# Clean-up of the two-block kernel: constants at the top, start-up loads and fills, the projection helpers, and token lists before the second block

A Trainium2 kernel in raw Bass, reviewed for correctness before it was run.

## The reference

~~~python
import jax, jax.numpy as jnp
from jax import lax
import numpy as np
D_MODEL = 1024
BATCH = 1
SEQ = 1024
DEPTH = 2
N_MIXERS = 2
PLE_DIM = 256
EPS = 1e-6
NEG_BIG = -1e30
A_HEADS = 16
A_KV_HEADS = 4
A_GROUP = A_HEADS // A_KV_HEADS
A_HEAD_DIM = D_MODEL // A_HEADS
A_WIDTH = A_HEADS * A_HEAD_DIM
A_KV_WIDTH = A_KV_HEADS * A_HEAD_DIM
A_IN = A_WIDTH + 2 * A_KV_WIDTH + A_WIDTH
WINDOW = 128
BLOCK = 128
B_HEADS = 16
B_NOPE = 64
B_ROPE = 32
B_VDIM = 64
B_WIDTH = B_HEADS * B_VDIM
Q_LORA = 384
KV_LORA = 256
B_IN = Q_LORA + KV_LORA + B_ROPE + B_WIDTH
ROPE_THETA = 10000.0
Q_BLOCK = 128
N_A = (DEPTH + 1) // 2
N_B = DEPTH // 2
def rms_norm(x, g):
    xf = x.astype(jnp.float32)
    y = xf * lax.rsqrt(jnp.mean(xf * xf, axis=-1, keepdims=True) + EPS)
    return (y * g.astype(jnp.float32)).astype(x.dtype)
def alibi_slopes(n):
    return 2.0 ** (-8.0 * jnp.arange(1, n + 1, dtype=jnp.float32) / n)
def rotate(x, cos, sin):
    half = x.shape[-1] // 2
    x1, x2 = x[..., :half], x[..., half:]
    return jnp.concatenate([x1 * cos - x2 * sin, x1 * sin + x2 * cos], axis=-1)
def windowed_gqa(u, w_in, sink, w_out):
    B_, S, _ = u.shape
    nb = S // BLOCK
    proj = u @ w_in
    q, k, v, z = jnp.split(proj, [A_WIDTH, A_WIDTH + A_KV_WIDTH, A_WIDTH + 2 * A_KV_WIDTH], axis=-1)
    q = q.reshape(B_, nb, BLOCK, A_KV_HEADS, A_GROUP, A_HEAD_DIM).swapaxes(0, 1)
    k = k.reshape(B_, S, A_KV_HEADS, A_HEAD_DIM)
    v = v.reshape(B_, S, A_KV_HEADS, A_HEAD_DIM)
    pad = ((0, 0), (BLOCK, BLOCK), (0, 0), (0, 0))
    kp = jnp.pad(k, pad)
    vp = jnp.pad(v, pad)
    scale = A_HEAD_DIM ** -0.5
    slopes = alibi_slopes(A_HEADS).reshape(A_KV_HEADS, A_GROUP)
    sink_l = sink.astype(jnp.float32).reshape(A_KV_HEADS, A_GROUP)
    qi = jnp.arange(BLOCK)
    kj = jnp.arange(3 * BLOCK)
    rel = (kj[None, :] - BLOCK) - qi[:, None]
    dist = jnp.abs(rel).astype(jnp.float32)
    in_window = jnp.abs(rel) <= WINDOW
    def block_fn(args):
        q_blk, b = args
        start = b * BLOCK
        k_blk = lax.dynamic_slice_in_dim(kp, start, 3 * BLOCK, axis=1)
        v_blk = lax.dynamic_slice_in_dim(vp, start, 3 * BLOCK, axis=1)
        s_pos = start - BLOCK + kj
        valid = in_window & ((s_pos >= 0) & (s_pos < S))[None, :]
        logits = jnp.einsum('bqkgd,bskd->bkgqs', q_blk, k_blk).astype(jnp.float32) * scale
        logits = logits - slopes[:, :, None, None] * dist
        logits = jnp.where(valid, logits, NEG_BIG)
        sink_col = jnp.broadcast_to(sink_l[None, :, :, None, None], logits.shape[:-1] + (1,))
        probs = jax.nn.softmax(jnp.concatenate([logits, sink_col], axis=-1), axis=-1)[..., :-1]
        return jnp.einsum('bkgqs,bskd->bqkgd', probs.astype(v_blk.dtype), v_blk)
    o = lax.map(block_fn, (q, jnp.arange(nb)))
    o = o.swapaxes(0, 1).reshape(B_, S, A_WIDTH)
    return (o * jax.nn.silu(z)) @ w_out
def mla(u, w_in, q_norm, w_qb, kv_norm, w_kvb, w_out):
    B_, S, _ = u.shape
    nb = S // Q_BLOCK
    proj = u @ w_in
    cq, ckv, k_rope, z = jnp.split(proj, [Q_LORA, Q_LORA + KV_LORA, Q_LORA + KV_LORA + B_ROPE], axis=-1)
    q = (rms_norm(cq, q_norm) @ w_qb).reshape(B_, S, B_HEADS, B_NOPE + B_ROPE)
    q_nope, q_rope = q[..., :B_NOPE], q[..., B_NOPE:]
    kv = (rms_norm(ckv, kv_norm) @ w_kvb).reshape(B_, S, B_HEADS, B_NOPE + B_VDIM)
    k_nope, v = kv[..., :B_NOPE], kv[..., B_NOPE:]
    half = B_ROPE // 2
    inv_freq = ROPE_THETA ** (-jnp.arange(half, dtype=jnp.float32) / half)
    ang = jnp.arange(S, dtype=jnp.float32)[:, None] * inv_freq[None, :]
    cos, sin = jnp.cos(ang).astype(u.dtype), jnp.sin(ang).astype(u.dtype)
    q_rope = rotate(q_rope, cos[:, None, :], sin[:, None, :])
    k_rope = rotate(k_rope, cos, sin)
    scale = (B_NOPE + B_ROPE) ** -0.5
    qn = q_nope.reshape(B_, nb, Q_BLOCK, B_HEADS, B_NOPE).swapaxes(0, 1)
    qr = q_rope.reshape(B_, nb, Q_BLOCK, B_HEADS, B_ROPE).swapaxes(0, 1)
    def block_fn(args):
        qn_b, qr_b = args
        logits = (jnp.einsum('bqhd,bshd->bhqs', qn_b, k_nope)
                  + jnp.einsum('bqhr,bsr->bhqs', qr_b, k_rope)).astype(jnp.float32) * scale
        probs = jax.nn.softmax(logits, axis=-1)
        return jnp.einsum('bhqs,bshd->bqhd', probs.astype(v.dtype), v)
    o = lax.map(block_fn, (qn, qr)).swapaxes(0, 1).reshape(B_, S, B_WIDTH)
    return (o * jax.nn.silu(z)) @ w_out
def first_inputs(seed: int = 0) -> dict:
    key = jax.random.key(seed)
    ks = jax.random.split(key, 18)
    f32 = jnp.float32
    nrm = lambda k, shape, s: jax.random.normal(k, shape, f32) * s
    gain = lambda k, shape: 1.0 + 0.05 * jax.random.normal(k, shape, f32)
    return {
        "x": jax.random.normal(ks[0], (BATCH, SEQ, D_MODEL), f32),
        "p": jax.random.normal(ks[1], (DEPTH, BATCH, SEQ, PLE_DIM), f32),
        "norm_g": gain(ks[2], (DEPTH, D_MODEL)),
        "a_w_in": nrm(ks[3], (N_A, D_MODEL, A_IN), D_MODEL ** -0.5),
        "a_sink": nrm(ks[4], (N_A, A_HEADS), 1.0),
        "a_w_out": nrm(ks[5], (N_A, A_WIDTH, D_MODEL), A_WIDTH ** -0.5),
        "b_w_in": nrm(ks[6], (N_B, D_MODEL, B_IN), D_MODEL ** -0.5),
        "b_q_norm": gain(ks[7], (N_B, Q_LORA)),
        "b_w_qb": nrm(ks[8], (N_B, Q_LORA, B_HEADS * (B_NOPE + B_ROPE)), Q_LORA ** -0.5),
        "b_kv_norm": gain(ks[9], (N_B, KV_LORA)),
        "b_w_kvb": nrm(ks[10], (N_B, KV_LORA, B_HEADS * (B_NOPE + B_VDIM)), KV_LORA ** -0.5),
        "b_w_out": nrm(ks[11], (N_B, B_WIDTH, D_MODEL), B_WIDTH ** -0.5),
        "ple_w": nrm(ks[12], (DEPTH, PLE_DIM, D_MODEL), PLE_DIM ** -0.5),
        "ple_norm_g": gain(ks[13], (DEPTH, D_MODEL)),
        "ple_w_gate": nrm(ks[14], (DEPTH, D_MODEL, D_MODEL), D_MODEL ** -0.5),
        "final_norm_g": gain(ks[15], (D_MODEL,)),
    }
def first_block(x, p, norm_g, a_w_in, a_sink, a_w_out, b_w_in, b_q_norm, b_w_qb,
              b_kv_norm, b_w_kvb, b_w_out, ple_w, ple_norm_g, ple_w_gate, final_norm_g):
    h = x
    for i in range(DEPTH):
        u = rms_norm(h, norm_g[i])
        j = i // N_MIXERS
        if i % N_MIXERS == 0:
            y = windowed_gqa(u, a_w_in[j], a_sink[j], a_w_out[j])
        else:
            y = mla(u, b_w_in[j], b_q_norm[j], b_w_qb[j], b_kv_norm[j], b_w_kvb[j], b_w_out[j])
        h = h + y
        gate = jax.nn.sigmoid(rms_norm(h, ple_norm_g[i]) @ ple_w_gate[i])
        h = h + (p[i] @ ple_w[i]) * gate
    return rms_norm(h, final_norm_g)
DEPTH_2 = 1
SSM_HEADDIM = 64
SSM_HEADS = 16
SSM_INNER = SSM_HEADS * SSM_HEADDIM
SSM_GROUPS = 2
SSM_HPG = SSM_HEADS // SSM_GROUPS
SSM_STATE = 64
CONV_K = 4
CHUNK = 128
CONV_DIM = SSM_INNER + 2 * SSM_GROUPS * SSM_STATE
ATT_HEADS = 8
ATT_HEADDIM = 128
ATT_INNER = ATT_HEADS * ATT_HEADDIM
N_BRANCHES = 2
IN_SPLITS = (SSM_INNER, CONV_DIM, SSM_HEADS, ATT_INNER, ATT_INNER, ATT_INNER, ATT_INNER, ATT_HEADS, N_BRANCHES * D_MODEL)
IN_COLS = int(sum(IN_SPLITS))
def _rmsnorm(x, w):
    xf = x.astype(jnp.float32)
    y = xf * lax.rsqrt(jnp.mean(xf * xf, axis=-1, keepdims=True) + EPS)
    return (y * w.astype(jnp.float32)).astype(x.dtype)
def _causal_depthwise_conv(u, w, b):
    ch = u.shape[-1]
    out = lax.conv_general_dilated(
        u, w[:, None, :].astype(u.dtype), window_strides=(1,), padding=[(CONV_K - 1, 0)],
        dimension_numbers=("NWC", "WIO", "NWC"), feature_group_count=ch)
    return out + b.astype(u.dtype)
def _ssd_branch(z, xbc, dt_raw, conv_w, conv_b, dt_bias, a_log, d_skip, ssm_norm_w):
    bsz, s, _ = xbc.shape
    g, r, p, n = SSM_GROUPS, SSM_HPG, SSM_HEADDIM, SSM_STATE
    nc = s // CHUNK
    xbc = jax.nn.silu(_causal_depthwise_conv(xbc, conv_w, conv_b))
    xs, bm, cm = jnp.split(xbc, [SSM_INNER, SSM_INNER + g * n], axis=-1)
    xs = xs.reshape(bsz, s, g, r, p)
    dt = jax.nn.softplus(dt_raw.astype(jnp.float32) + dt_bias.astype(jnp.float32)).reshape(bsz, s, g, r)
    a = dt * (-jnp.exp(a_log.astype(jnp.float32))).reshape(g, r)
    xdt = xs.astype(jnp.float32) * dt[..., None]
    xc = xdt.reshape(bsz, nc, CHUNK, g, r, p)
    bc = bm.astype(jnp.float32).reshape(bsz, nc, CHUNK, g, n)
    cc = cm.astype(jnp.float32).reshape(bsz, nc, CHUNK, g, n)
    ac = a.reshape(bsz, nc, CHUNK, g, r).transpose(0, 3, 4, 1, 2)
    a_cs = jnp.cumsum(ac, axis=-1)
    tril = jnp.tril(jnp.ones((CHUNK, CHUNK), dtype=bool))
    seg = a_cs[..., :, None] - a_cs[..., None, :]
    lmat = jnp.exp(jnp.where(tril, seg, -jnp.inf))
    cb = jnp.einsum("bclgn,bcsgn->bgcls", cc, bc)
    y_diag = jnp.einsum("bgrcls,bcsgrp->bclgrp", cb[:, :, None] * lmat, xc)
    decay_states = jnp.exp(a_cs[..., -1:] - a_cs)
    states = jnp.einsum("bclgn,bgrcl,bclgrp->bcgrpn", bc, decay_states, xc)
    states = jnp.concatenate([jnp.zeros_like(states[:, :1]), states], axis=1)
    cs = jnp.cumsum(jnp.pad(a_cs[..., -1], ((0, 0), (0, 0), (0, 0), (1, 0))), axis=-1)
    tril_c = jnp.tril(jnp.ones((nc + 1, nc + 1), dtype=bool))
    decay_chunk = jnp.exp(jnp.where(tril_c, cs[..., :, None] - cs[..., None, :], -jnp.inf))
    new_states = jnp.einsum("bgrzc,bcgrpn->bzgrpn", decay_chunk, states)
    prev_states = new_states[:, :-1]
    y_off = jnp.einsum("bclgn,bcgrpn,bgrcl->bclgrp", cc, prev_states, jnp.exp(a_cs))
    y = (y_diag + y_off).reshape(bsz, s, g, r, p) + d_skip.astype(jnp.float32).reshape(g, r)[..., None] * xs.astype(jnp.float32)
    y = y.reshape(bsz, s, SSM_INNER).astype(z.dtype)
    return _rmsnorm(y * jax.nn.silu(z), ssm_norm_w)
def _fox_branch(q, k, v, z, f_logit, b_f):
    bsz, s, _ = q.shape
    nb = s // Q_BLOCK
    q = q.reshape(bsz, s, ATT_HEADS, ATT_HEADDIM).transpose(0, 2, 1, 3)
    k = k.reshape(bsz, s, ATT_HEADS, ATT_HEADDIM).transpose(0, 2, 1, 3)
    v = v.reshape(bsz, s, ATT_HEADS, ATT_HEADDIM).transpose(0, 2, 1, 3)
    log_f = jax.nn.log_sigmoid(f_logit.astype(jnp.float32) + b_f.astype(jnp.float32))
    f_cum = jnp.cumsum(log_f, axis=1).transpose(0, 2, 1)
    scale = ATT_HEADDIM ** -0.5
    qb = q.reshape(bsz, ATT_HEADS, nb, Q_BLOCK, ATT_HEADDIM).transpose(2, 0, 1, 3, 4)
    fq = f_cum.reshape(bsz, ATT_HEADS, nb, Q_BLOCK).transpose(2, 0, 1, 3)
    qpos = jnp.arange(s, dtype=jnp.int32).reshape(nb, Q_BLOCK)
    kpos = jnp.arange(s, dtype=jnp.int32)
    def one_block(args):
        qi, fi, pi = args
        logits = jnp.einsum("bhqd,bhkd->bhqk", qi, k).astype(jnp.float32) * scale
        logits = logits + fi[..., :, None] - f_cum[..., None, :]
        logits = jnp.where(pi[:, None] >= kpos[None, :], logits, -jnp.inf)
        probs = jax.nn.softmax(logits, axis=-1).astype(v.dtype)
        return jnp.einsum("bhqk,bhkd->bhqd", probs, v)
    o = lax.map(one_block, (qb, fq, qpos))
    o = o.transpose(1, 0, 3, 2, 4).reshape(bsz, s, ATT_INNER)
    return o * jax.nn.silu(z)
def second_inputs(seed: int = 0) -> dict:
    key = jax.random.key(seed)
    ks = jax.random.split(key, 20)
    d = D_MODEL
    x = jax.random.normal(ks[0], (BATCH, SEQ, d), jnp.float32)
    c = jax.random.normal(ks[1], (BATCH, d), jnp.float32)
    w_ada = jax.random.normal(ks[2], (d, 3 * d), jnp.float32) * d ** -0.5 * 0.5
    b_ada = jax.random.normal(ks[3], (3 * d,), jnp.float32) * 0.01
    norm_w = 1.0 + 0.05 * jax.random.normal(ks[4], (d,), jnp.float32)
    w_in = jax.random.normal(ks[5], (d, IN_COLS), jnp.float32) * d ** -0.5
    conv_w = jax.random.normal(ks[6], (CONV_K, CONV_DIM), jnp.float32) * 0.5
    conv_b = jax.random.normal(ks[7], (CONV_DIM,), jnp.float32) * 0.02
    dt0 = jnp.exp(jax.random.uniform(ks[8], (SSM_HEADS,), jnp.float32, np.log(1e-3), np.log(1e-1)))
    dt_bias = dt0 + jnp.log(-jnp.expm1(-dt0))
    a_log = jnp.log(jax.random.uniform(ks[9], (SSM_HEADS,), jnp.float32, 1.0, 16.0))
    d_skip = 1.0 + 0.1 * jax.random.normal(ks[10], (SSM_HEADS,), jnp.float32)
    ssm_norm_w = 1.0 + 0.05 * jax.random.normal(ks[11], (SSM_INNER,), jnp.float32)
    b_f = jnp.linspace(1.0, 6.0, ATT_HEADS, dtype=jnp.float32) + 0.1 * jax.random.normal(ks[12], (ATT_HEADS,), jnp.float32)
    b_gate = jax.random.normal(ks[13], (N_BRANCHES * d,), jnp.float32) * 0.01
    w_proj_ssm = jax.random.normal(ks[14], (SSM_INNER, d), jnp.float32) * SSM_INNER ** -0.5
    w_proj_att = jax.random.normal(ks[15], (ATT_INNER, d), jnp.float32) * ATT_INNER ** -0.5
    w_out = jax.random.normal(ks[16], (d, d), jnp.float32) * d ** -0.5
    final_norm_w = 1.0 + 0.05 * jax.random.normal(ks[17], (d,), jnp.float32)
    return {"x": x, "c": c, "w_ada": w_ada, "b_ada": b_ada, "norm_w": norm_w, "w_in": w_in,
            "conv_w": conv_w, "conv_b": conv_b, "dt_bias": dt_bias, "a_log": a_log, "d_skip": d_skip,
            "ssm_norm_w": ssm_norm_w, "b_f": b_f, "b_gate": b_gate, "w_proj_ssm": w_proj_ssm,
            "w_proj_att": w_proj_att, "w_out": w_out, "final_norm_w": final_norm_w}
def second_block(x, c, w_ada, b_ada, norm_w, w_in, conv_w, conv_b, dt_bias, a_log, d_skip,
              ssm_norm_w, b_f, b_gate, w_proj_ssm, w_proj_att, w_out, final_norm_w):
    ada = jax.nn.silu(c) @ w_ada + b_ada
    shift, scale, gate = jnp.split(ada, 3, axis=-1)
    offsets = [int(o) for o in np.cumsum(IN_SPLITS)[:-1]]
    for _ in range(DEPTH_2):
        h = _rmsnorm(x, norm_w) * (1.0 + scale[:, None, :]) + shift[:, None, :]
        proj = jnp.einsum("bsd,de->bse", h, w_in)
        z_ssm, xbc, dt_raw, q, k, v, z_att, f_logit, g_logit = jnp.split(proj, offsets, axis=-1)
        y_ssm = _ssd_branch(z_ssm, xbc, dt_raw, conv_w, conv_b, dt_bias, a_log, d_skip, ssm_norm_w)
        y_att = _fox_branch(q, k, v, z_att, f_logit, b_f)
        g_ssm, g_att = jnp.split(jax.nn.sigmoid(g_logit + b_gate), N_BRANCHES, axis=-1)
        merged = g_ssm * jnp.einsum("bse,ed->bsd", y_ssm, w_proj_ssm) + g_att * jnp.einsum("bse,ed->bsd", y_att, w_proj_att)
        x = x + gate[:, None, :] * jnp.einsum("bsd,de->bse", merged, w_out)
    return _rmsnorm(x, final_norm_w)
def setup_inputs(seed=0):
    out = dict(first_inputs(seed))
    for name, value in second_inputs(seed + 1).items():
        if name != "x":
            out[name + "_2"] = value
    return out
def reference(
    x, p, norm_g, a_w_in, a_sink, a_w_out, b_w_in, b_q_norm, b_w_qb, b_kv_norm, b_w_kvb,
    b_w_out, ple_w, ple_norm_g, ple_w_gate, final_norm_g, c_2, w_ada_2, b_ada_2, norm_w_2,
    w_in_2, conv_w_2, conv_b_2, dt_bias_2, a_log_2, d_skip_2, ssm_norm_w_2, b_f_2, b_gate_2,
    w_proj_ssm_2, w_proj_att_2, w_out_2, final_norm_w_2,
):
    x = first_block(
        x, p, norm_g, a_w_in, a_sink, a_w_out, b_w_in, b_q_norm, b_w_qb, b_kv_norm, b_w_kvb,
        b_w_out, ple_w, ple_norm_g, ple_w_gate, final_norm_g,
    )
    return second_block(
        x, c_2, w_ada_2, b_ada_2, norm_w_2, w_in_2, conv_w_2, conv_b_2, dt_bias_2, a_log_2,
        d_skip_2, ssm_norm_w_2, b_f_2, b_gate_2, w_proj_ssm_2, w_proj_att_2, w_out_2,
        final_norm_w_2,
    )
_drawn_inputs = setup_inputs
def setup_inputs(seed=0):
    import zlib
    import numpy as np
    out = dict(_drawn_inputs(seed))
    spreads = {}
    factors = {'norm_g': 4.57,
     'a_sink': 45.376,
     'b_q_norm': 8.0,
     'b_kv_norm': 8.0,
     'ple_norm_g': 4.572,
     'b_ada_2': 7.773,
     'norm_w_2': 4.378,
     'conv_b_2': 25.476,
     'd_skip_2': 38.096,
     'ssm_norm_w_2': 6.324,
     'b_gate_2': 31.485}
    for name, (base, spread) in spreads.items():
        noise = np.random.default_rng([zlib.crc32(name.encode()), seed]).standard_normal(out[name].shape)
        drawn = base * np.exp(spread * noise) if base else spread * noise
        out[name] = __import__('jax').numpy.asarray(drawn.astype(out[name].dtype))
    for name, factor in factors.items():
        out[name] = (out[name] * factor).astype(out[name].dtype)
    return out
~~~

## The kernel before

This version passed the check below.

Parts that the change does not touch are left out, as marked.

~~~python
from contextlib import ExitStack
import concourse.bass as bass
from concourse import mybir
F32 = mybir.dt.float32
F32R = mybir.dt.float32r
ALU = mybir.AluOpType
ACT = mybir.ActivationFunctionType
AX = mybir.AxisListType.X
P = 128
T = 1024
H = 512
EPS = 1e-6
NEG = -1e30
A_HD, A_KV, A_GRP = 64, 4, 4
B_HEADS = 16
B_SCALE = 96.0 ** -0.5
C_SCALE = 128.0 ** -0.5
Z_SSM, XBC, DT, Q_ATT, K_ATT, V_ATT, Z_ATT, F_ATT, G_LOG = 0, 1024, 2304, 2320, 3344, 4368, 5392, 6416, 6424
PLE_ORDER = [("gate", 0), ("ple", 0)] + [(nm, n) for n in range(1, 6) for nm in ("ple", "gate")] + [
    ("ple", 6), ("ple", 7), ("gate", 6), ("gate", 7)]
Z_ORDER = [5, 6, 7, 0, 1, 2, 3, 4]
GP_ORDER = [(nm, n) for nm in ("ga", "pa") for n in range(3)] + [(nm, n) for n in range(3, 8) for nm in ("ga", "pa")]
X_ORDER = [0, 1, 2, 3, 8, 9, 4, 5, 6, 7]
def weight_plan():
    pl = []
    def add(name, arr, j, K, *cols):
        pl.append((name, arr, j, K, cols))
    def full(name, arr, j, K, c0, n):
        for i in range(n):
            add(name, arr, j, K, (c0 + 128 * i, c0 + 128 * i + 128))
    full("av", "a_w_in", 0, 1024, 1280, 2)
    full("az", "a_w_in", 0, 1024, 1536, 8)
    for g in range(A_KV):
        if g % 2 == 0:
            add("ak", "a_w_in", 0, 1024, (1024 + 64 * g, 1152 + 64 * g))
        full("aq", "a_w_in", 0, 1024, 256 * g, 2)
    full("ao", "a_w_out", 0, 1024, 0, 8)
    def ple(j):
        def block(nm, n):
            if nm == "gate":
                add(nm, "ple_w_gate", j, 1024, (128 * n, 128 * n + 128))
            else:
                add(nm, "ple_w", j, 256, (128 * n, 128 * n + 128))
        for nm, n in PLE_ORDER:
            block(nm, n)
    ple(0)
    full("bq", "b_w_in", 0, 1024, 0, 3)
    full("bkv", "b_w_in", 0, 1024, 384, 2)
    add("brope", "b_w_in", 0, 1024, (None, 64), (640, 672), (656, 672), (640, 656))
    for n in Z_ORDER:
        add("bz", "b_w_in", 0, 1024, (672 + 128 * n, 800 + 128 * n))
    def bq(h):
        c = 96 * h
# ... lines 54 to 70 left out
    W = "w_in_2"
# ... lines 72 to 92 left out
VECS = [("norm_g0", 8), ("norm_g1", 8), ("pn0", 8), ("pn1", 8), ("fng", 8), ("bqn", 3), ("bkn", 2), ("nw2", 8),
        ("ssn", 8), ("fnw2", 8), ("bg", 16), ("cb", 10), ("cw", 40), ("c", 8), ("bada", 24), ("dsk", 8)]
VOFF = {}
# ... lines 96 to 99 left out
NV = _o
# ... lines 101 to 124 left out
def build(nc, xT, pT, wflat, wada, vecs, rows, cst, abias, tabs, out):
    PLAN = weight_plan()
    WOFF = [0]
# ... lines 128 to 130 left out
    with root:
        names = [0]
        BASE = 16512
# ... lines 134 to 155 left out
        def sem(name):
            return root.enter_context(nc.semaphore(name))
        ps = root.enter_context(nc.psum_tensor("ps", [P, 8, H], F32))
# ... lines 159 to 162 left out
        dcount = {}
        def dma(key, dst, src, *toks):
            if key not in dsem:
                dsem[key] = sem("d_" + key)
# ... lines 167 to 171 left out
        x2d = nc.dram_tensor("x2d", (8, P, T), F32, kind="Internal").ap()
        hd = nc.dram_tensor("hd", (8, P, T), F32, kind="Internal").ap()
        md = nc.dram_tensor("md", (8, P, T), F32, kind="Internal").ap()
        RAWN, WN = 2, 2
        raw = [sb([P, T]) for _ in range(RAWN)]
        whi = [sb([P, T], F32R) for _ in range(WN)]
        wlo = [sb([P, T], F32R) for _ in range(WN)]
        csb = sb([P, 2, P])
        ident, tri = csb[:, 0, :], csb[:, 1, :]
        idr = sb([P, P], F32R)
        mnr = sb([P, P], F32R)
        ones = sb([P, P])
        vec = sb([P, NV])
        row = sb([P, 16])
        eps = sb([P, 2])
        RA = sb([P, T])
        NT = 4
        TMPO = cur[0]
        tmp = [sb([P, H]) for _ in range(NT)]
        ada = sb([P, 24])
        gsc = sb([P, 8])
        bgn = vec[:, VOFF["bg"]:VOFF["bg"] + 16]
        UO = cur[0]
        OO = UO + 65536
        YO = OO + 32768
        Uh, Ul = at(UO, [P, 8, T], F32R), at(UO + 32768, [P, 8, T], F32R)
        OG = at(OO, [P, 8, T])
        hT = at(YO, [P, 8, T])
        U2h, U2l = at(OO, [P, 8, T], F32R), at(YO + 32768, [P, 8, T], F32R)
        RC, RB = at(YO + 65536, [P, T]), at(229344 - 4096, [P, T])
        tfree = [[] for _ in range(NT)]
        tcur = [0]
        def tmp_get():
            i = tcur[0] % NT
            tcur[0] += 1
            return i, tmp[i][:, :], tfree[i]
        def v(name, k):
            return vec[:, VOFF[name] + k:VOFF[name] + k + 1]
        bfree = [[] for _ in range(8)]
        c_vec = dma("cst", vec[:, :], vecs)
        c_csb = dma("cst", csb[:, :, :], cst[0:2].rearrange("a p n -> p a n"))
        mneg = tmp[0][:, 0:P]
        c_neg = dma("cst", mneg, cst[2])
        c_all = dma("cst", row[:, :], rows[:, 576:592])
        t_one = dv.do(lambda e: e.memset(ones[:, :], 1.0))
        t_eps = [dv.do(lambda e: e.memset(eps[:, 0:1], EPS)), dv.do(lambda e: e.memset(eps[:, 1:2], EPS * EPS))]
        t_idr = dv.do(lambda e: e.tensor_copy(idr[:, :], ident), c_all)
        t_mnr = dv.do(lambda e: e.tensor_copy(mnr[:, :], mneg), c_all)
        tfree[0] = [t_mnr]
        for q in (pe, ac, po, dv):
            q.wait(c_all, t_mnr)
        wl_tok, ws_tok, wd_tok = {}, {}, {}
        def po_part(fn, *toks):
            t = po.do(fn, *toks, po.last())
            po.wait(t)
            return t
        def w_load(i):
            if i >= len(PLAN):
                return
            n = block_width(PLAN[i])
            src = wflat[WOFF[i]:WOFF[i] + P * n].rearrange("(p c) -> p c", p=P)
            wl_tok[i] = dma(f"w{i % RAWN}", raw[i % RAWN][:, 0:n], src, ws_tok.get(i - RAWN))
        def w_split(i):
            if i >= len(PLAN):
                return
            n = block_width(PLAN[i])
            r, hi, lo = raw[i % RAWN][:, 0:n], whi[i % WN][:, 0:n], wlo[i % WN][:, 0:n]
            a = ac.do(lambda e: e.activation(hi, r, ACT.Copy), wl_tok[i], wd_tok.get(i - WN))
            q = dv if i < 2 or PLAN[i][0] in ("ple", "gate") else po
            ws_tok[i] = q.do(lambda e: e.tensor_tensor(lo, r, hi, ALU.subtract), a, wd_tok.get(i - WN))
            w_load(i + RAWN)
        for i in range(RAWN):
            w_load(i)
        htok = [dma(f"x{k}", hT[:, k, :], xT[k * P:(k + 1) * P, :]) for k in range(8)]
        for i in range(WN):
            w_split(i)
        wcur = [0]
        def w_get(name):
            i = wcur[0]
            wcur[0] += 1
            assert PLAN[i][0] == name, (PLAN[i], name)
            nk = PLAN[i][3] // P
            m = block_width(PLAN[i]) // nk
            n = nk * m
            hi = whi[i % WN][:, 0:n].rearrange("p (k m) -> p k m", k=nk)
            lo = wlo[i % WN][:, 0:n].rearrange("p (k m) -> p k m", k=nk)
            return i, hi, lo, nk, m, ws_tok[i]
        def w_done(i, tok):
            wd_tok[i] = tok
            w_split(i + WN)
        def mm(o, l, r, start, stop, tok):
            f = lambda e: e.matmul(o, l, r, start=start, stop=stop)
            return pe.do(f, inc=tok)
        def mm3(o, lh, ll, rh, rl, first, last, tok=None):
            mm(o, lh, rh, first, False, False)
            mm(o, lh, rl, False, False, False)
            return mm(o, ll, rh, False, last, last if tok is None else tok)
        class Act:
            def __init__(self, hi, lo, n):
                self.hi, self.lo = hi, lo
                self.tok = [[[], []] for _ in range(n)]
        turn_of = {}
        lbanks = [0, 1]
        def bank_get(bs=None):
            bs = bs or lbanks
            key = tuple(bs)
            turn_of[key] = turn_of.get(key, -1) + 1
            return bs[turn_of[key] % len(bs)]
        nowb = [0]
        def lin_first(name, n, U, evac):
            w = [w_get(name) for _ in range(n)]
            for x in w:
                pe.wait(x[5])
            for k in range(8):
                for j, (i, hi, lo, nk, m, _) in enumerate(w):
                    for hf in range(2):
                        sl = slice(hf * H, hf * H + H)
                        pe.wait(U.tok[k][hf])
                        t = mm3(ps[:, 2 * j + hf, :], hi[:, k, :], lo[:, k, :], U.hi[:, k, sl], U.lo[:, k, sl], k == 0, k == 7)
                        if k == 7:
                            x = (j, hf, ps[:, 2 * j + hf, :], t)
                            if hf == 1:
                                w_done(i, t)
                            bfree[2 * j + hf] = evac(*x)
        def lin_fm(name, U, evac, bs=None, mid=None):
            i, hi, lo, nk, m, wt = w_get(name)
            pe.wait(wt)
            for hf in range(2):
                b = bank_get(bs)
                pe.wait(bfree[b])
                o = ps[0:m, b, :]
                sl = slice(hf * H, hf * H + H)
                for k in range(nk):
                    pe.wait(U.tok[k][hf])
                    if mid is not None and hf == 1 and k == 5:
                        mid()
                    t = mm3(o, hi[:, k, :], lo[:, k, :], U.hi[:, k, sl], U.lo[:, k, sl], k == 0, k == nk - 1)
                if hf == 1:
                    w_done(i, t)
                nowb[0] = b
                bfree[b] = evac(hf, o, t)
                yield
        def lin_tm(name, U, evac, bs=None):
            i, hi, lo, nk, m, wt = w_get(name)
            pe.wait(wt)
            per = min(8, H // m)
            for t0 in range(0, 8, per):
                b = bank_get(bs)
                pe.wait(bfree[b])
                for tt in range(per):
                    o = ps[:, b, tt * m:(tt + 1) * m]
                    tk = slice((t0 + tt) * P, (t0 + tt + 1) * P)
                    for k in range(nk):
                        pe.wait(U.tok[k][(t0 + tt) // 4])
                        t = mm3(o, U.hi[:, k, tk], U.lo[:, k, tk], hi[:, k, :], lo[:, k, :], k == 0, k == nk - 1)
                if t0 + per >= 8:
                    w_done(i, t)
                bfree[b] = evac(t0, per, ps[:, b, 0:per * m], t)
                yield
        def run(g):
            for _ in g:
                pass
        class Sq:
            def __init__(self, acc, n, *free):
                self.acc, self.n, self.i = acc, n, [0, 0]
                self.tok, self.rt, self.bs = [list(free), list(free)], [None, None], None
            def add(self, hf, src, tok, scale=1.0):
                sl = slice(hf * H, hf * H + H)
                acc = self.acc[:, sl]
                if self.i[hf] == 0:
                    t = ac.do(lambda e: e.activation(acc, src, ACT.Square, scale=scale), tok, self.tok[hf])
                else:
                    i, tt, fr = tmp_get()
                    a = ac.do(lambda e: e.activation(tt, src, ACT.Square, scale=scale), tok, fr)
                    t = dv.do(lambda e: e.tensor_tensor(acc, acc, tt, ALU.add), a, self.tok[hf])
                    tfree[i] = [t]
                self.i[hf] += 1
                self.tok[hf] = [t]
            def total(self, hf):
                b = bank_get(self.bs)
                pe.wait(bfree[b], self.tok[hf], t_one)
                return b, mm(ps[:, b, :], ones[:, :], self.acc[:, hf * H:hf * H + H], True, True, True)
            def rstd(self, hf):
                if self.rt[hf] is None:
                    acc = self.acc[:, hf * H:hf * H + H]
                    b, t = self.total(hf)
                    a = ac.do(lambda e: e.activation(acc, ps[:, b, :], ACT.Ln, bias=eps[:, 0:1], scale=1.0 / self.n), t)
                    bfree[b] = [a]
                    self.rt[hf] = ac.do(lambda e: e.activation(acc, acc, ACT.Exp, scale=-0.5), a)
                return self.rt[hf]
        alt = [0]
        def split(hi, lo, src, *toks):
            a = ac.do(lambda e: e.activation(hi, src, ACT.Copy), *toks)
            alt[0] += 1
            q = po if alt[0] % 3 == 0 else dv
            b = q.do(lambda e: e.tensor_tensor(lo, src, hi, ALU.subtract), a, *toks)
            return [a, b]
        def split_ps(hi, lo, src, tok, *free, scale=None):
            if scale is None:
                a = ac.do(lambda e: e.activation(hi, src, ACT.Copy), tok, *free)
                b = dv.do(lambda e: e.tensor_tensor(lo, src, hi, ALU.subtract), a, *free)
            else:
                a = ac.do(lambda e: e.activation(hi, src, ACT.Copy, scale=scale), tok, *free)
                b = dv.do(lambda e: e.scalar_tensor_tensor(lo, src, scale, hi, ALU.mult, ALU.subtract), a, *free)
            return [a, b]
        def stage(U, k, hf, src, gain, tok, *free):
            hi, lo = U.hi[:, k, hf * H:hf * H + H], U.lo[:, k, hf * H:hf * H + H]
            a = ac.do(lambda e: e.activation(hi, src, ACT.Identity, scale=gain), tok, *free)
            b = dv.do(lambda e: e.scalar_tensor_tensor(lo, src, gain, hi, ALU.mult, ALU.subtract), a, *free)
            U.tok[k][hf] = [a, b]
        def normed(U, src, gain, n, N, *free):
            for hf in range(2):
                sl = slice(hf * H, hf * H + H)
                for k in range(n):
                    i, tt, fr = tmp_get()
                    t = dv.do(lambda e: e.scalar_tensor_tensor(tt, src(k)[:, sl], gain(k), N.acc[:, sl], ALU.mult, ALU.mult), N.rstd(hf), fr)
                    U.tok[k][hf] = split(U.hi[:, k, sl], U.lo[:, k, sl], tt, t, *free)
                    tfree[i] = list(U.tok[k][hf])
        def scaled(o, t, N, hf):
# ... lines 391 to 414 left out
        def half(hf):
            return slice(hf * H, hf * H + H)
        def residual_out(name, U, hT, htok, N, U2, gain, *free):
            for n in range(8):
# ... lines 419 to 425 left out
        def og_split(U, OG, otok, *free, ks=range(8)):
            for hf in range(2):
                for k in ks:
                    U.tok[k][hf] = split(U.hi[:, k, half(hf)], U.lo[:, k, half(hf)], OG[:, k, half(hf)], otok[k][hf], *free)
        def phase_ada(o_acc, o_ar, o_cs, t_ada):
            acc = at(o_acc, [P, 3072])
            ar = [at(o_ar + 2048 * i, [P, 512]) for i in range(6)]
            cs = at(o_cs, [P, 8])
            cv = vec[:, VOFF["c"]:VOFF["c"] + 8]
            a = ac.do(lambda e: e.activation(cs[:, :], cv, ACT.Silu))
            fr = [[] for _ in range(6)]
            prev = [a] * 6
            n = 0
            def load(k, c):
                if k < 8:
                    ld[c] = dma(f"ada{c}", ar[c][:, :], wada[k * P:(k + 1) * P, c * H:(c + 1) * H], fr[c])
            ld = [None] * 6
            for c in range(6):
                load(0, c)
            for k in range(8):
                for c in range(6):
# ... lines 447 to 453 left out
                    load(k + 1, c)
                yield
            b = bank_get()
            pe.wait(bfree[b], prev)
            for i in range(24):
                t = mm(ps[:, b, i:i + 1], acc[:, i * P:(i + 1) * P], ones[:, 0:1], True, True, i == 23)
            d = dv.do(lambda e: e.tensor_tensor(ada[:, :], ps[:, b, 0:24], vec[:, VOFF["bada"]:VOFF["bada"] + 24], ALU.add), t)
            bfree[b] = [d]
            d = dv.do(lambda e: e.scalar_tensor_tensor(gsc[:, :], ada[:, 8:16], 1.0, vec[:, VOFF["nw2"]:VOFF["nw2"] + 8],
                                                       ALU.add, ALU.mult), d)
            d = dv.do(lambda e: e.tensor_tensor(gsc[:, :], gsc[:, :], vec[:, VOFF["fng"]:VOFF["fng"] + 8], ALU.mult), d)
            t_ada.append(d)
        U = Act(Uh, Ul, 8)
        N = Sq(RA, T)
# ... lines 468 to 472 left out
        Y = region(YO)
        Vh, Vl = Y([P, 8, 256], F32R), Y([P, 8, 256], F32R)
        Kh, Kl = Y([P, T], F32R), Y([P, T], F32R)
        QQ = Y([P, 4, T], F32R)
# ... lines 477 to 484 left out
        def ev_v(blk, hf, o, t):
            i, tt, d = scaled(o, t, N, hf)
            def turn():
                b = bank_get()
                pe.wait(bfree[b], d)
                for c in range(4):
                    oc, src = ps[:, b, c * P:(c + 1) * P], tt[:, c * P:(c + 1) * P]
                    t2 = pe.do(lambda e: e.transpose(oc, src, ident), inc=(c == 3))
                tfree[i] = [t2]
                cs, ts = slice(blk * P, blk * P + P), slice(4 * hf, 4 * hf + 4)
                bfree[b] = split_ps(Vh[:, ts, cs], Vl[:, ts, cs], ps[:, b, :].rearrange("p (a m) -> p a m", a=4), t2, fA)
                vtok.extend(bfree[b])
# ... lines 497 to 516 left out
        def proj_group(g):
            btok[:] = [dma("ab", bia[:, :, :], abias[4 * g:4 * g + 4].rearrange("a p n -> p a n"), bia_free)]
            ktok.clear()
            qtok.clear()
# ... lines 521 to 546 left out
        def around(i):
            b = i % 8
            lo_b, hi_b = max(b - 1, 0), min(b + 1, 7)
            return lo_b, hi_b - lo_b + 1, (lo_b - b + 1) * P
        def s1(i):
            g, b = divmod(i, 8)
            lo_b, nb, c0 = around(i)
            nk, S, M = nb * P, sc[i % 3], sm[i % 3]
            mxs = []
            for r in range(4):
                bank = 2 + r
                pe.wait(bfree[bank], ktok, qtok)
                o = ps[:, bank, 0:nk]
                ks = slice(lo_b * P, lo_b * P + nk)
                qs = slice(b * P, b * P + P)
# ... lines 562 to 589 left out
        def s2(i):
            nb = around(i)[1]
            S = sc[i % 3]
# ... lines 593 to 625 left out
        NA = 8 * A_KV
# ... lines 627 to 658 left out
        N = Sq(RA, T, dv.last())
        U2 = Act(U2h, U2l, 8)
        residual_out("ao", U1, hT, htok, N, U2, lambda k: v("pn0", k), f1, dv.last(), ac.last(), po.last())
        def phase_ple(j, U, N, after):
            Ph, Pl = at(UO + 24576, [P, 2, T], F32R), at(UO + 57344, [P, 2, T], F32R)
            praw = [at(UO + 49152 + 4096 * k, [P, T]) for k in range(2)]
            PP = Act(Ph, Pl, 2)
# ... lines 666 to 700 left out
        U = Act(Uh, Ul, 8)
        NB = Sq(RB, T, f1)
        hw, hh = [], [[] for _ in range(8)]
        def after0(n, hf, hs, t, PP):
# ... lines 705 to 707 left out
            if hf:
                hw.append(dma("hd", hd[n], hT[:, n, :], hh[n]))
        phase_ple(0, U2, N, after0)
        def close():
# ... lines 712 to 717 left out
        Y = region(YO)
        CQ = Act(Y([P, 3, T], F32R), Y([P, 3, T], F32R), 3)
        CK = Act(Y([P, 2, T], F32R), Y([P, 2, T], F32R), 2)
        Ks = [(Y([P, T], F32R), Y([P, T], F32R)) for _ in range(2)]
        ktab = Y([P, T])
        tkt = dma("tab", ktab[:, :], tabs[0], fence())
        NQ, NK = Sq(RA, 384, fence()), Sq(RC, 256, fence())
        for base, n, name, Nc in ((0, 3, "bq", NQ), (3, 2, "bkv", NK)):
# ... lines 726 to 748 left out
        def ev_rope(hf, o, t):
            sl = half(hf)
            i, tt, d = scaled(o, t, NB, hf)
            fr, tk = rope(tt, ktab[:, sl], d, Ks[0][0][64:96, sl], Ks[0][1][64:96, sl], [tkt])
            tfree[i] = fr
            for x in range(2):
                kr_tok[hf].append(po_part(lambda e, x=x: e.tensor_copy(Ks[1][x][64:96, sl], Ks[0][x][64:96, sl]), tk))
            return [d]
        dv.wait(tkt)
# ... lines 758 to 764 left out
        R = region(UO)
        Qs = [(R([P, T], F32R), R([P, T], F32R)) for _ in range(2)]
        VV = R([P, 8, 2, P], F32R)
        PT = [(R([P, 8, 256], F32R), R([P, 8, 256], F32R)) for _ in range(2)]
# ... lines 769 to 771 left out
        vb, vb_free, vg = [Y([P, H]), Y([P, H])], [[], []], None
        qt_tok = dma("tab", qtab[:, :], tabs[1])
        dv.wait(qt_tok)
        pe.wait(kr_tok[0], kr_tok[1])
# ... lines 776 to 781 left out
        def proj_head(h):
            s = h % 2
            def ev_q(hf, o, t):
                sl = half(hf)
                r = split_ps(Qs[s][0][0:64, sl], Qs[s][1][0:64, sl], o[0:64], t, slot_free[s], scale=B_SCALE)
                fr, tk = rope(o, qtab[:, sl], t, Qs[s][0][64:96, sl], Qs[s][1][64:96, sl], slot_free[s])
                q_tok[s][hf] = r + tk
                return r + fr
            yield from lin_fm("hq", CQ, ev_q, pbank)
            def ev_k(hf, o, t):
                sl = half(hf)
# ... lines 793 to 795 left out
            if s == 0:
                yield from lin_fm("hk", CK, ev_k, pbank)
                return
            for hf in range(2):
                src = RA[64 * hf:64 * hf + 64, 0:H]
                k2_free[hf] = k_tok[s][hf] = split_ps(Ks[s][0][0:64, half(hf)], Ks[s][1][0:64, half(hf)], src, k2_tok[hf], slot_free[s])
                yield
        def proj_pair():
            got = [None, None]
# ... lines 805 to 807 left out
            def turn(c2, b):
# ... lines 809 to 811 left out
                for c in range(4):
                    t = pe.do(lambda e: e.transpose(ps[:, b, c * P:(c + 1) * P], vb[c2][:, c * P:(c + 1) * P], ident), inc=(c == 3))
                vb_free[c2] = [t]
                src = ps[:, b, :].rearrange("p (a two m) -> p a two m", a=4, two=2)
# ... lines 816 to 821 left out
            next(lin)
            yield
            next(lin)
            yield
            run(lin)
            turn(0, 7)
            yield
            turn(1, 6)
            yield
        mx_tok, exp_tok, rc_tok, sc_tok, p_free, pt_tok, pt_free = {}, {}, {}, {}, [[], [], []], {}, [[], []]
        def s1(i):
            h, b = divmod(i, 8)
            s, w, u = h % 2, i % 2, i % 3
            qs = slice(b * P, b * P + P)
            pe.wait(bfree[2 * w], bfree[2 * w + 1], q_tok[s][b // 4], k_tok[s][0], k_tok[s][1])
            for c in range(2):
                ks = half(c)
                t = mm3(ps[:, 2 * w + c, :], Qs[s][0][0:96, qs], Qs[s][1][0:96, qs], Ks[s][0][0:96, ks], Ks[s][1][0:96, ks], True, True, c == 1)
            if b == 7:
                slot_free[s] = [t]
# ... lines 842 to 855 left out
        def s2(i):
            b, u, pr = i % 8, i % 3, (i // 2) % 2
            cs = slice((b % 2) * P, (b % 2) * P + P)
            pt_tok[i] = []
            for c in range(2):
                pe.wait(bfree[4 + c], sc_tok[i])
                for j in range(4 * c, 4 * c + 4):
                    o = ps[:, 4 + c, (j % 4) * P:(j % 4 + 1) * P]
                    t = pe.do(lambda e: e.transpose(o, Pm[u][:, j * P:(j + 1) * P], ident), inc=(j % 4 == 3))
                src = ps[:, 4 + c, :].rearrange("p (j q) -> p j q", j=4)
                js = slice(4 * c, 4 * c + 4)
                bfree[4 + c] = split_ps(PT[pr][0][:, js, cs], PT[pr][1][:, js, cs], src, t, pt_free[pr])
                pt_tok[i] += bfree[4 + c]
            p_free[u] = [t]
        def s3(p):
# ... lines 871 to 879 left out
            if p % 8 == 7:
                v_free[:] = [t]
            qs = slice((p % 4) * 256, (p % 4) * 256 + 256)
            vr = slice(64 * odd, 64 * odd + 64)
            i, tt, fr = tmp_get()
            n, hf = h // 2, (p % 4) // 2
# ... lines 886 to 894 left out
        run(proj_pair())
        run(proj_head(0))
        pbank[:] = [7]
        bg = None
        NI = 8 * B_HEADS
        for i in range(NI + 4):
            if i % 8 == 0 and i < NI:
                if bg is not None:
                    run(bg)
                bg = proj_head(i // 8 + 1) if i // 8 + 1 < B_HEADS else None
            if 3 <= i < NI + 3:
                s2(i - 3)
            if 1 <= i < NI + 1:
                s1b(i - 1)
            if i < NI:
                s1(i)
            if i >= 5 and i % 2:
                s3((i - 5) // 2)
            if 15 <= i < NI - 1 and i % 16 in (15, 1, 3, 4):
                if i % 16 == 15:
                    vg = proj_pair()
                next(vg)
            if i % 2 == 0 and bg is not None:
                next(bg, None)
        fence_all()
        lbanks[:] = [0, 1, 2, 3]
        htok = [dma(f"x{k}", hT[:, k, :], hd[k], hw[-1]) for k in range(8)]
        U = Act(Uh, Ul, 8)
        og_split(U, OG, og_out)
        N, NB, NC = Sq(RA, T), Sq(RB, T), Sq(RC, T)
        U2 = Act(U2h, U2l, 8)
        residual_out("bo", U, hT, htok, N, U2, lambda k: v("pn1", k), dv.last(), ac.last(), po.last())
        def after1(n, hf, hs, t, PP):
            NB.add(hf, hs, t)
            NC.add(hf, hs, t, scale=v("fng", n))
        phase_ple(1, U2, N, after1)
        U = Act(Uh, Ul, 8)
        uf = [pe.last()]
        lbanks[:] = list(range(8))
        va, r2, s1_tok = [], [], []
        for hf in range(2):
            b1, t1 = NB.total(hf)
            b2, t2 = NC.total(hf)
            rb, rc = RB[:, half(hf)], RC[:, half(hf)]
            d = dv.do(lambda e: e.tensor_scalar(rb, ps[:, b1, :], EPS, None, ALU.mult), t1, t2)
            va.append(dv.do(lambda e: e.tensor_tensor(rc, ps[:, b2, :], rb, ALU.add), d))
            bfree[b1] = bfree[b2] = [va[hf]]
        for hf in range(2):
            rc = RC[:, half(hf)]
            va[hf] = ac.do(lambda e: e.activation(rc, rc, ACT.Ln, bias=eps[:, 1:2], scale=1.0 / T), va[hf])
        for hf in range(2):
            rc = RC[:, half(hf)]
            r2.append(ac.do(lambda e: e.activation(rc, rc, ACT.Exp, scale=-0.5), va[hf]))
        todo = []
        for hf in range(2):
            for k in range(8):
                i, tt, fr = tmp_get()
                src, sh = hT[:, k, half(hf)], ada[:, k:k + 1]
                hi, lo = Uh[:, k, half(hf)], Ul[:, k, half(hf)]
                d = dv.do(lambda e: e.scalar_tensor_tensor(tt, src, gsc[:, k:k + 1], RC[:, half(hf)], ALU.mult, ALU.mult), r2[hf], fr, t_ada)
                a = ac.do(lambda e: e.activation(hi, tt, ACT.Identity, bias=sh), d, uf)
                def low(k=k, hf=hf, i=i, tt=tt, sh=sh, hi=hi, lo=lo, a=a):
                    d = dv.do(lambda e: e.scalar_tensor_tensor(lo, tt, sh, hi, ALU.add, ALU.subtract), a, uf)
                    tfree[i] = [d]
                    U.tok[k][hf] = [a, d]
                todo.append(low)
                if len(todo) > 1:
                    todo.pop(0)()
        todo.pop(0)()
        rt = []
        for hf in range(2):
            rb = RB[:, half(hf)]
            rt.append(ac.do(lambda e: e.activation(rb, rb, ACT.Ln, bias=eps[:, 0:1], scale=1.0 / (T * EPS)), va[hf]))
        for hf in range(2):
            rb = RB[:, half(hf)]
            rt[hf] = ac.do(lambda e: e.activation(rb, rb, ACT.Exp, scale=-0.5), rt[hf])
        x_tok, xw = [], []
        for k in range(8):
            d = [dv.do(lambda e: e.scalar_tensor_tensor(hT[:, k, half(hf)], hT[:, k, half(hf)], v("fng", k), RB[:, half(hf)], ALU.mult, ALU.mult),
                       U.tok[k][hf], rt[hf]) for hf in range(2)]
            x_tok.append(d)
            xw.append(dma("x2", x2d[k], hT[:, k, :], d))
        x_done = [xw[-1], x_tok]
        X = region(OO)
        XS = X([P, 8, T])
        BT, CT = X([P, T]), X([P, T])
        XDT = X([P, 8, H])
        BK = X([P, 8, P])
        CB = X([P, 8, P])
        PS = X([P, 8, H])
        MLO = OO + 32768 + 8192 + 16384 + 4096 + 4096 + 16384
        ML = [X([P, T]) for _ in range(2)]
        CP = X([P, T])
# ... lines 988 to 992 left out
        Z = region(229344 - 1024)
        AF, noff = Z([P, 192]), Z([P, 8, 8])
        trw = []
        CP = [CP, at(YO + 61440, [P, T])]
        def softplus_all(o, t):
            a = dv.do(lambda e: e.tensor_tensor(s_[:, :], o, rw[:, 0:192], ALU.add), t, trw)
            a = dv.do(lambda e: e.tensor_tensor(s_[:, :], s_[:, :], rw[:, 192:384], ALU.mult), a)
            b = dv.do(lambda e: e.tensor_scalar(e_[:, :], s_[:, :], -1.0, None, ALU.mult), a)
            b = dv.do(lambda e: e.tensor_tensor(e_[:, :], e_[:, :], s_[:, :], ALU.min), b)
            c = ac.do(lambda e: e.activation(e_[:, :], e_[:, :], ACT.Exp), b)
            b = dv.do(lambda e: e.tensor_scalar(d_[:, :], e_[:, :], 2.0, None, ALU.add), c)
# ... lines 1004 to 1013 left out
        def step_sizes():
            parts = []
            def ev(hf, o, t):
# ... lines 1017 to 1019 left out
                return [a]
            yield from lin_fm("dtf", U, ev)
            b = bank_get()
            pe.wait(bfree[b])
            for hf, (i, tt, a) in enumerate(parts):
                pe.wait(a)
                for c in range(4):
                    o = ps[:, b, (4 * hf + c) * 24:(4 * hf + c + 1) * 24]
                    t = pe.do(lambda e: e.transpose(o, tt[0:24, c * P:(c + 1) * P], ident[0:24, 0:24]), inc=(c == 3))
                tfree[i] = [t]
            d = softplus_all(ps[:, b, 0:192], t)
# ... lines 1031 to 1035 left out
        def cumsums():
            b = bank_get()
            pe.wait(bfree[b], af_tok)
            mm(ps[:, b, 0:192], tri, AF[:, :], True, True, False)
# ... lines 1040 to 1055 left out
        for n in X_ORDER:
            if n == 2:
                trw.append(dma("rw", rw[:, :], rows[:, 0:576], [U.tok[k] for k in range(8)], x_tok))
                dv.wait(U.tok, x_tok)
                run(step_sizes())
# ... lines 1061 to 1064 left out
            def ev(hf, o, t, n=n, dst=dst, cp=cp):
# ... lines 1066 to 1072 left out
                w = VOFF["cw"] + 4 * n
                d = dv.do(lambda e: e.tensor_scalar(d_h, x[:, s0:s0 + H], vec[:, w:w + 1], v("cb", n), ALU.mult, ALU.add), cp, xz)
                for j in (1, 2, 3):
                    d = dv.do(lambda e, j=j: e.scalar_tensor_tensor(d_h, x[:, s0 + j:s0 + j + H], vec[:, w + j:w + j + 1], d_h,
                                                                    ALU.mult, ALU.add), d)
                if hf == 1:
# ... lines 1079 to 1087 left out
        for c2 in range(2):
            b = bank_get()
            pe.wait(bfree[b], xb_tok[8])
            for c in range(4):
                o = ps[:, b, c * P:(c + 1) * P]
                t = pe.do(lambda e, o=o, c=c, c2=c2: e.transpose(o, BT[:, (4 * c2 + c) * P:(4 * c2 + c + 1) * P], ident), inc=(c == 3))
            a = ac.do(lambda e, b=b, c2=c2: e.activation(BK[:, 4 * c2:4 * c2 + 4, :].rearrange("p c n -> p (c n)"), ps[:, b, :], ACT.Copy), t)
            bfree[b] = [a]
            bk_tok.append(a)
        ys_tok = [[[], []] for _ in range(8)]
        NS = Sq(RA, T, dv.last())
        def gate_tiles():
            for n in range(8):
                def ev(hf, o, t):
# ... lines 1102 to 1107 left out
                    return [a]
                yield from lin_fm("zs", U, ev)
        zg = gate_tiles()
        lbanks[:] = list(range(8))
        gfree = []
        for g in range(2):
            rg = slice(64 * g, 64 * g + 64)
            cb_tok = []
            for c2 in range(2):
                b = bank_get()
                pe.wait(bfree[b], xb_tok[8], xb_tok[9])
                for c in range(4):
                    cs = slice((4 * c2 + c) * P, (4 * c2 + c + 1) * P)
                    t = mm(ps[:, b, c * P:(c + 1) * P], BT[rg, cs], CT[rg, cs], True, True, c == 3)
                src = ps[:, b, :].rearrange("p (c n) -> p c n", c=4)
# ... lines 1123 to 1128 left out
            def weigh(r):
                h = 8 * g + r
                M, C = ML[r % 2], CP[r % 2]
                e1, e2 = [], []
                for hf in range(2):
                    b = bank_get()
                    pe.wait(bfree[b])
                    for c in range(4):
# ... lines 1137 to 1139 left out
                    for c in range(4):
                        cc = 4 * hf + c
                        dd.append(dv.do(lambda e: e.tensor_scalar(M[:, cc * P:(cc + 1) * P], ps[:, b, c * P:(c + 1) * P], nv[:, cc, h:h + 1], 0.0,
                                                                  ALU.add, ALU.min), t, ml_free[r % 2]))
                    e1.append(ac.do(lambda e: e.activation(M[:, half(hf)], M[:, half(hf)], ACT.Exp), dd))
                    a = ac.do(lambda e: e.activation(C[rg, half(hf)], ps[rg, b, :], ACT.Exp), t, dd, cp_free[r % 2])
# ... lines 1146 to 1152 left out
            for c in range(8):
                b = bank_get()
                pe.wait(bfree[b], [xb_tok[4 * g + j] for j in range(4)])
                for j in range(4):
                    o = ps[:, b, j * P:(j + 1) * P]
                    t = pe.do(lambda e, o=o, j=j, c=c, g=g: e.transpose(o, XS[:, 4 * g + j, c * P:(c + 1) * P], ident), inc=(j == 3))
                src = ps[:, b, :].rearrange("p (h n) -> p h n", h=8)
                dtb = spv[:, c, 8 * g:8 * g + 8].unsqueeze(2).to_broadcast([P, 8, 64])
# ... lines 1161 to 1180 left out
            def sums_of(r):
                h = 8 * g + r
                M, C = ML[r % 2], CP[r % 2]
# ... lines 1184 to 1210 left out
        Y = region(YO)
        YS = Act(Y([P, 8, T], F32R), Y([P, 8, T], F32R), 8)
# ... lines 1213 to 1233 left out
        Y = region(YO)
# ... lines 1235 to 1240 left out
        FB = [Y([P, T]), RA]
# ... lines 1242 to 1392 left out
        OS = Act(at(YO, [P, 8, T], F32R), at(YO + 32768, [P, 8, T], F32R), 8)
# ... lines 1394 to 1426 left out
        U = U3
# ... lines 1428 to 1430 left out
        N = Sq(RA, T)
# ... lines 1432 to 1448 left out
def kernel(**inputs):
# ... lines 1450 to 1474 left out
    r = np.concatenate([np.tile(np.concatenate([f["dt_bias_2"], f["b_f_2"]]), 8), np.tile(sgn, 8),
                        np.tile(np.concatenate([f["a_log_2"], np.zeros(8, np.float32)]), 8), f["a_sink"][0]])
# ... lines 1477 to 1492 left out
    aps = [nc.dram_tensor("in_" + n, a.shape, F32, kind="ExternalInput").ap() for n, a in arrays.items()]
    out = nc.dram_tensor("out0", (T, T), F32, kind="ExternalOutput").ap()
# ... lines 1495 to 1498 left out
~~~

## The change

The edit strips names that no longer serve a purpose from a long hand-synchronised kernel. The start-up transfers and the small Vector fills stay in their places and order, but their completion tokens are no longer bound to variables, because one wait on `c_all` and `t_mnr` covers them all. The token-major projection helper goes, since projections now run through `lin_first` and `lin_fm`, with PE transposes where the other layout is needed. Two head constants and one empty list go as well. The emitted program should be the same as before.

~~~diff
--- before.py
+++ after.py
@@ -10,9 +10,9 @@
 T = 1024
 H = 512
 EPS = 1e-6
 NEG = -1e30
-A_HD, A_KV, A_GRP = 64, 4, 4
+A_KV = 4
 B_HEADS = 16
 B_SCALE = 96.0 ** -0.5
 C_SCALE = 128.0 ** -0.5
 Z_SSM, XBC, DT, Q_ATT, K_ATT, V_ATT, Z_ATT, F_ATT, G_LOG = 0, 1024, 2304, 2320, 3344, 4368, 5392, 6416, 6424
@@ -207,16 +207,17 @@
             return i, tmp[i][:, :], tfree[i]
         def v(name, k):
             return vec[:, VOFF[name] + k:VOFF[name] + k + 1]
         bfree = [[] for _ in range(8)]
-        c_vec = dma("cst", vec[:, :], vecs)
-        c_csb = dma("cst", csb[:, :, :], cst[0:2].rearrange("a p n -> p a n"))
+        dma("cst", vec[:, :], vecs)
+        dma("cst", csb[:, :, :], cst[0:2].rearrange("a p n -> p a n"))
         mneg = tmp[0][:, 0:P]
-        c_neg = dma("cst", mneg, cst[2])
+        dma("cst", mneg, cst[2])
         c_all = dma("cst", row[:, :], rows[:, 576:592])
         t_one = dv.do(lambda e: e.memset(ones[:, :], 1.0))
-        t_eps = [dv.do(lambda e: e.memset(eps[:, 0:1], EPS)), dv.do(lambda e: e.memset(eps[:, 1:2], EPS * EPS))]
-        t_idr = dv.do(lambda e: e.tensor_copy(idr[:, :], ident), c_all)
+        dv.do(lambda e: e.memset(eps[:, 0:1], EPS))
+        dv.do(lambda e: e.memset(eps[:, 1:2], EPS * EPS))
+        dv.do(lambda e: e.tensor_copy(idr[:, :], ident), c_all)
         t_mnr = dv.do(lambda e: e.tensor_copy(mnr[:, :], mneg), c_all)
         tfree[0] = [t_mnr]
         for q in (pe, ac, po, dv):
             q.wait(c_all, t_mnr)
@@ -309,25 +310,8 @@
                 if hf == 1:
                     w_done(i, t)
                 nowb[0] = b
                 bfree[b] = evac(hf, o, t)
-                yield
-        def lin_tm(name, U, evac, bs=None):
-            i, hi, lo, nk, m, wt = w_get(name)
-            pe.wait(wt)
-            per = min(8, H // m)
-            for t0 in range(0, 8, per):
-                b = bank_get(bs)
-                pe.wait(bfree[b])
-                for tt in range(per):
-                    o = ps[:, b, tt * m:(tt + 1) * m]
-                    tk = slice((t0 + tt) * P, (t0 + tt + 1) * P)
-                    for k in range(nk):
-                        pe.wait(U.tok[k][(t0 + tt) // 4])
-                        t = mm3(o, U.hi[:, k, tk], U.lo[:, k, tk], hi[:, k, :], lo[:, k, :], k == 0, k == nk - 1)
-                if t0 + per >= 8:
-                    w_done(i, t)
-                bfree[b] = evac(t0, per, ps[:, b, 0:per * m], t)
                 yield
         def run(g):
             for _ in g:
                 pass
@@ -930,9 +914,9 @@
         phase_ple(1, U2, N, after1)
         U = Act(Uh, Ul, 8)
         uf = [pe.last()]
         lbanks[:] = list(range(8))
-        va, r2, s1_tok = [], [], []
+        va, r2 = [], []
         for hf in range(2):
             b1, t1 = NB.total(hf)
             b2, t2 = NC.total(hf)
             rb, rc = RB[:, half(hf)], RC[:, half(hf)]
~~~

## The check

The check is the build for the chip, then a run in the instruction-level simulator with its race detector on. The run must end, and the outputs must be finite and agree with the reference within bounds. The ways it can end:

A. it passes
B. a data race: two accesses to the same memory (SBUF, PSUM or DRAM) that nothing orders, a PSUM bank conflict among them
C. a semaphore race: a wait that different increments can meet, or an increment or clear that is not ordered with a wait and can change what the wait sees
D. deadlock or hang: instructions wait on each other for ever, whether the build finds the cycle, the simulator stops, or the run times out
E. NaN or inf turns up in an output or on the way
F. wrong values: finite, but they differ from the reference by more than the check allows
G. a read of memory that was never written or still holds another tile's data, or an access out of bounds
H. the build refuses the kernel: no space, an operand or instruction that the hardware rules do not allow, or a check of the builder such as low-precision accumulation
I. the chip stops the program with an error

## The review, before the run

The first question is whether any emitted instruction, wait or increment changes.

**Start-up DMAs.** Before and after, four `dma("cst", ...)` calls run in the same order: `vec`, `csb`, `mneg`, `row`. Only the bindings `c_vec`, `c_csb` and `c_neg` go; the calls stay. If one transfer had been dropped, `c_all` would count 48 instead of 64 on that semaphore. All four remain, so the wait value is unchanged. `c_all` is the last token of a semaphore that these four transfers share, so its full count needs all four to have landed. Partial counts cannot satisfy it.

**Vector fills.** The list `t_eps = [...]` becomes two plain `dv.do` statements. The list evaluated left to right, so `eps[:, 0:1]` is still filled before `eps[:, 1:2]`. The `idr` copy still waits on `c_all`, and the `mnr` copy follows it. The Vector sequence is memset ones, memset eps twice, copy idr, copy mnr: five instructions before and five after. Later tick values therefore do not move.

**Who orders the readers.** `eps` is read by ScalarE as an activation bias in `rstd` and before the second block. `idr` is a rounded identity, presumably for the PE. Both rest on `for q in (pe, ac, po, dv): q.wait(c_all, t_mnr)`. `t_mnr` is the last of the five Vector instructions, so reaching it covers `eps` and `idr`. `ones` is covered too, and `total` also names `t_one`. No visible wait named `t_eps` or `t_idr`.

**Reuse of `tmp[0]`.** `mneg` lives in `tmp[0]`, and `tfree[0] = [t_mnr]` is untouched, so the first `tmp_get` still waits for the copy.

**Removal of `lin_tm`.** The diff takes 17 lines. It shows the `yield` that closes `lin_fm` as removed and the one that closed `lin_tm` as kept. Both sit 16 spaces deep inside the outer `for`. The surviving `yield` therefore follows `bfree[b] = evac(hf, o, t)` in the `hf` loop. `lin_fm` remains a generator with two yields per block, as `next(lin)`, `run(lin)` and `yield from lin_fm(...)` need. A lost or dedented yield would have broken the background interleaving; this one is intact.

Defining a generator emits nothing, so removing it costs no weight block, bank turn or semaphore count. The visible projections use `lin_fm`: "hq", "hk", "dtf" and "zs". `ev_v(blk, hf, o, t)` has the four-argument signature of `lin_first` and transposes on the PE. The MLA value path also transposes, in `turn`.

**Removal of `A_HD`, `A_GRP` and `s1_tok`.** Visible code uses literals instead: `64 * g`, `256 * g`, `range(4)`, `abias[4 * g:4 * g + 4]`. `A_KV` is kept and is used in the plan and in `NA`. `va, r2 = [], []` unpacks two lists into two names, and the loops below use only `va` and `r2`.

**Buffers, banks, numerics.** No SBUF offset changes, because no `sb` or `at` call moved. PSUM banks, `bfree`, the weight ring and the dtypes are unchanged. Races, deadlock, NaN, wrong values and stale reads could only come from a changed instruction stream, and none is visible.

**Least trusted place.** A removed name could still be used in a section left out: the long stretch of the forgetting-attention branch, where a value projection might call `lin_tm`, or the host preparation in `kernel`, where `A_GRP` might shape the ALiBi tables. Either would raise a NameError while the kernel is built. The visible style argues against it: token-major data is made by transposes and head sizes are literals.

Chances: A 94%, B 0.5%, C 0.5%, D 0.5%, E 0.3%, F 0.7%, G 0.5%, H 2.7%, I 0.3%.

Forecast: A.

## The result

The version passed the check.

## Which parts matter

Each of these was run through the same check:

- the change without its part at lines 14 to 14 (from `A_HD, A_KV, A_GRP = 64, 4, 4`) of the kernel before: passed the check
- the change without its part at lines 211 to 218 (from `c_vec = dma("cst", vec[:, :], vecs)`) of the kernel before: passed the check
- the change without its part at lines 313 to 329 (from `yield`) of the kernel before: passed the check

## Why

The change alters Python names around emitted instructions and, as far as the printed code shows, no instruction, wait or address. The whole version passed, and so did each of the three runs with one part left out. None of those three parts therefore depends on another of them to pass.

**Start-up transfers.** The calls on key `"cst"` stay four in number and in the same order: `vec`, `csb`, `mneg`, `row`. Only the last token, `c_all`, is kept. The body of `dma` is partly left out. If each call adds the usual 16 to the shared semaphore, the last wait is for 64, which all four transfers must finish to reach. The slip would have been to delete a call along with its name. Without `dma("cst", mneg, cst[2])`, the copy `dv.do(lambda e: e.tensor_copy(mnr[:, :], mneg), c_all)` would read memory that nothing had written (not run).

**Vector fills.** The list display `t_eps = [...]` evaluated its two `dv.do` calls from left to right. As statements they keep that order and still sit before `t_mnr`. Five Vector instructions are emitted on both sides: `ones`, `eps` twice, `idr`, `mnr`. The tokens of everything later on Vector therefore keep their values.

**Readers of `eps` and `idr`.** ScalarE reads `eps[:, 0:1]` in `rstd`, and `eps[:, 1:2]` in the Ln before the second block. `for q in (pe, ac, po, dv): q.wait(c_all, t_mnr)` orders those reads. `t_mnr` belongs to the last of the five, and the ScalarE and VectorE queues are strict FIFO (the Trainium skill, "TensorE: Matmul & The Clock Gate"). If every `dv.do` adds one to the same Vector semaphore, which its left-out body does not show, the count of `t_mnr` also needs the earlier fills to have completed. Moving an `eps` fill below the line that makes `t_mnr` would have left the fill outside that wait (not run).

**`tmp[0]`.** `mneg` borrows this slot, and `tfree[0] = [t_mnr]` is unchanged. The first user through `tmp_get` still gets the copy's token to wait on.

**The removed helper.** The diff pairs the `yield` of `lin_fm` with the first removed line and keeps the one that closed `lin_tm`. Both have the same indent, so the surviving text is still `bfree[b] = evac(hf, o, t)` followed by `yield` inside the `hf` loop. Had the `yield` been lost, `lin_fm` would be a plain function returning `None`, and `yield from lin_fm("hq", CQ, ev_q, pbank)` would fail at build time (not run). An uncalled generator function emits nothing, so weight slots, `bank_get` turns and `w_done` calls stay as they were.

**Names.** `A_HD`, `A_GRP`, `s1_tok`, `c_vec`, `c_csb`, `c_neg`, `t_eps` and `t_idr` are not read in the visible code, and neither is `lin_tm`. Because the kernel was built and run, no path that executed reads any of them.

**Not settled.** No dump of the two instruction streams is shown, so their equality is read from the code. No run left out the `s1_tok` edit alone. The left-out lines could still name a removed variable on a path that never executes.

## On a chip

By the visible code the change adds nothing to that, because it moves no instruction, wait or address.

## The review in hindsight

The forecast was right. The deciding step was to ask first "whether any emitted instruction, wait or increment changes" and then to count: four `"cst"` transfers and five Vector instructions on each side, with `t_mnr` last. The reading of the diff around the surviving `yield` was also needed, since the hunk looks as if it cuts the end of `lin_fm`.

One argument was weaker than it sounded. The review says that `ev_v(blk, hf, o, t)` "has the four-argument signature of `lin_first`", as a sign that `lin_tm` is not its caller. `lin_tm` also called its `evac` with four arguments: `evac(t0, per, ps[:, b, 0:per * m], t)`. The count alone separates nothing. What does separate them is the body: `scaled(o, t, N, hf)` and `slice(4 * hf, 4 * hf + 4)` use the second argument as a half index, which fits `lin_first` and not `per`.

The place trusted least, a removed name still used in the left-out code, was the sensible one. The build and the run close it for every path that executed.

## What to carry to other kernels

When a clean-up drops token names, check that the calls that made them remain in the same number and order, and that a kept wait still covers all of them: for transfers, the full count of a semaphore that they share, and for an engine's instructions, a count that the earlier ones must also have reached. When a helper is deleted next to a similar one, rebuild the surviving text from the diff, because identical closing lines can be paired across the two functions. Where the call is not shown, tell a callback's caller by how the callback uses its arguments, since two helpers may pass the same number.
